# A change to a kernel

A Trainium2 kernel in raw Bass. Each change is traced through the code before it is run; then its result is given, and at the end why.

## The inputs

From the reference program:

~~~python
D_MODEL = 1024
BATCH = 1
SEQ = 512
DEPTH = 2
GRID_W = 64
CTX_LEN = 256
HEAD_DIM = 64
N_MIXERS = 4
GROUP_HEADS = D_MODEL // (N_MIXERS * HEAD_DIM)
GROUP_WIDTH = GROUP_HEADS * HEAD_DIM
KV_HEADS = GROUP_HEADS // 2
KV_WIDTH = KV_HEADS * HEAD_DIM
Q_BLOCK = 128
WINDOW = 128
ROPE_THETA = 10000.0
GLA_DK = HEAD_DIM // 2
GLA_KW = GROUP_HEADS * GLA_DK
GLA_GATE_RANK = 16
GLA_GATE_TAU = 16.0
GLA_CHUNK = 64
MLSTM_CHUNK = 64
D_FF = 4 * D_MODEL
N_MOD = 6
EPS = 1e-6
NEG = -1e30
IN_SPLITS = (GROUP_WIDTH, KV_WIDTH, KV_WIDTH,
             GROUP_WIDTH, KV_WIDTH, KV_WIDTH,
             GLA_KW, GLA_KW, GROUP_WIDTH, GROUP_WIDTH, 2 * GLA_GATE_RANK,
             GROUP_WIDTH, GROUP_WIDTH, GROUP_WIDTH, GROUP_WIDTH,
             2 * GROUP_HEADS, 2 * GROUP_HEADS)
IN_WIDTH = sum(IN_SPLITS)
kernel_name = 'hybrid_parallel_heads_dit_block'
_drawn_inputs = setup_inputs
def setup_inputs(seed: int = 0) -> dict:
    key = jax.random.key(seed)
    ks = jax.random.split(key, 24)
    f32 = jnp.float32
    nrm = lambda k, shape, s: jax.random.normal(k, shape, f32) * s
    D = D_MODEL
    return {
        'x': nrm(ks[0], (BATCH, SEQ, D), 1.0),
        'c': nrm(ks[1], (BATCH, D), 1.0),
        'ctx': nrm(ks[2], (BATCH, CTX_LEN, D), 1.0),
        'c_ctx': nrm(ks[3], (D,), 1.0),
        'w_mod': nrm(ks[4], (DEPTH, D, N_MOD * D), 0.5 * D ** -0.5),
        'b_mod': nrm(ks[5], (DEPTH, N_MOD * D), 0.02),
        'g_norm1': 1.0 + nrm(ks[6], (DEPTH, D), 0.02),
        'g_norm2': 1.0 + nrm(ks[7], (DEPTH, D), 0.02),
        'w_in': nrm(ks[8], (DEPTH, D, IN_WIDTH), D ** -0.5),
        'g_q_a': 1.0 + nrm(ks[9], (DEPTH, HEAD_DIM), 0.02),
        'g_k_a': 1.0 + nrm(ks[10], (DEPTH, HEAD_DIM), 0.02),
        'g_q_b': 1.0 + nrm(ks[11], (DEPTH, HEAD_DIM), 0.02),
        'g_k_b': 1.0 + nrm(ks[12], (DEPTH, HEAD_DIM), 0.02),
        'sink_b': nrm(ks[13], (DEPTH, GROUP_HEADS), 0.5),
        'w_gla_gate': nrm(ks[14], (DEPTH, 2, GLA_GATE_RANK, GLA_KW), GLA_GATE_RANK ** -0.5),
        'b_gla_gate': nrm(ks[15], (DEPTH, 2, GLA_KW), 0.1),
        'g_gla_out': 1.0 + nrm(ks[16], (DEPTH, HEAD_DIM), 0.02),
        'b_mlstm_i': nrm(ks[17], (DEPTH, 2, GROUP_HEADS), 0.1),
        'b_mlstm_f': 3.0 + nrm(ks[18], (DEPTH, 2, GROUP_HEADS), 0.5),
        'g_mlstm_out': 1.0 + nrm(ks[19], (DEPTH, HEAD_DIM), 0.02),
        'w_out': nrm(ks[20], (DEPTH, D, D), D ** -0.5),
        'w_mlp1': nrm(ks[21], (DEPTH, D, D_FF), D ** -0.5),
        'w_mlp2': nrm(ks[22], (DEPTH, D_FF, D), D_FF ** -0.5),
    }
def setup_inputs(seed=0):
    import zlib
    import numpy as np
    out = dict(_drawn_inputs(seed))
    spreads = {}
    factors = {'g_norm1': 6.718,
     'g_norm2': 4.381,
     'g_q_a': 8.0,
     'g_k_a': 8.0,
     'g_q_b': 8.0,
     'g_k_b': 8.0,
     'sink_b': 8.0,
     'b_gla_gate': 8.0,
     'g_gla_out': 8.0,
     'b_mlstm_i': 64.0,
     'g_mlstm_out': 64.0}
    for name, (base, spread) in spreads.items():
        noise = np.random.default_rng([zlib.crc32(name.encode()), seed]).standard_normal(out[name].shape)
        drawn = base * np.exp(spread * noise) if base else spread * noise
        out[name] = __import__('jax').numpy.asarray(drawn.astype(out[name].dtype))
    for name, factor in factors.items():
        out[name] = (out[name] * factor).astype(out[name].dtype)
    return out
~~~

## The kernel

This version passes the check below. Parts that the changes do not touch are left out, as marked.

~~~python
import numpy as np
import concourse.bass as bass
from concourse import mybir
F32 = mybir.dt.float32
F32R = mybir.dt.float32r
BF16 = mybir.dt.bfloat16
U8 = mybir.dt.uint8
ALU = mybir.AluOpType
ACT = mybir.ActivationFunctionType
AX_X = mybir.AxisListType.X
P = 128
D_MODEL = 1024
SEQ = 512
CTX = 256
T = SEQ + CTX
DEPTH = 2
GRID_W = 64
HD = 64
KD = D_MODEL // P
TILES = T // P
LAT_TILES = SEQ // P
GLA_DK = 32
GATE_RANK = 16
GLA_TAU = 16.0
# ... lines 25 to 30 left out
IN_SLOTS = 12
OUT_SLOTS = D_MODEL // WC
QUARTERS = 4
BLOCKS = 4
PROJ = IN_SLOTS + OUT_SLOTS
# ... lines 36 to 38 left out
FEATS = 13
# ... lines 40 to 69 left out
ORDER = ((4, 5, 0, 1, 2, 3), (5, 4, 3, 2, 1, 0))
LEVELS = (64, 32, 16, 8, 4, 2, 1)
C_IDENT, C_BLOCK, C_SWAP = 0, P, 2 * P
C_COS = 3 * P
# ... lines 74 to 80 stand in the diff
C_ALL = C_RIGHT + P
V_C = 0
# ... lines 83 to 95 left out
    def add(self, k=1):
        self.n += k
        return self.at(0)
# ... lines 99 to 109 left out
def build(nc, x_in, ctx_in, w_big, w_mod, vecs, consts, gla_gate, rows, out):
    def place(name, off, shape, dt=F32):
        return nc.alloc_sbuf_tensor_at(name, [P] + list(shape), dt, offset=off)
    base = (nc.sbuf_base + 63) // 64 * 64
    cur = [base]
    def keep(name, shape, dt=F32):
        size = int(np.prod(shape)) * {F32: 4, F32R: 4, BF16: 2, U8: 1}[dt]
        off = cur[0]
        cur[0] += (size + 31) // 32 * 32
        return place(name, off, shape, dt)
    RX = cur[0]
# ... lines 121 to 126 left out
    cst = keep("cst", [C_KEEP])
    ones = keep("ones", [1])
    lmask = keep("lmask", [8, P], U8)
    ident_b = keep("ident_b", [P], BF16)
    m_left = keep("m_left", [P], BF16)
# ... lines 132 to 137 stand in the diff
    modt = [modall[:, l * 2 * 48:(l + 1) * 2 * 48] for l in range(DEPTH)]
    gs = keep("gs", [KD, 2])
    mod_acc_at = cur[0]
    mod_part = keep("mod_part", [WC])
    csw = keep("csw", [KD, 32])
    wg = keep("wg", [2, P])
# ... lines 144 to 156 left out
    dcb = keep("dcb", [4, TILES])
    col = keep("col", [TILES, 2, 4, 4])
    ident = cst[:, C_IDENT:C_IDENT + P]
    block = cst[:, C_BLOCK:C_BLOCK + P]
    swap = cst[:, C_SWAP:C_SWAP + P]
    cos = cst[:, C_COS:C_COS + SEQ]
    sin = cst[:, C_SIN:C_SIN + SEQ]
# ... lines 164 to 169 stand in the diff
    RU = RS + KD * TB
    RV = RU + 16 * TB
    END = RV + 6 * 260 * 4 + 6 * 256 * 4 + 6 * 512 * 4
    assert END <= nc.sbuf_usable_end, (END, nc.sbuf_usable_end)
    h_hi = place("h_hi", RH, [KD, T], F32R)
    h_lo = place("h_lo", RS, [KD, T], F32R)
# ... lines 176 to 189 left out
    ft = [None] * FEATS
    v_ab = place("v_ab", RU + 6 * TB, [TILES, 256])
    for i in range(6):
        ft[i] = place(f"ft{i}", RU + i * TB, [T])
    for i in range(6, FEATS):
        ft[i] = place(f"ft{i}", RU + (i + 2) * TB, [T])
    SPARE = RU + 15 * TB
    vd1 = place("vd1", RV, [TILES, 4, 65])
# ... lines 198 to 238 left out
    st = [place(f"st{i}", RX + 5 * TB + i * 2048, [SEQ]) for i in range(2)]
# ... lines 240 to 246 left out
    ktc = [place(f"ktc{d}", RU + d * TB, [T]) for d in range(2)]
    r1 = place("r1", RU + 4 * TB, [T])
    r2 = place("r2", RU + 5 * TB, [T])
    lsf = place("lsf", SPARE, [T])
    bb = [place(f"bb{d}", RU + (6 + d) * TB, [T]) for d in range(2)]
    eqk = [place(f"eqk{b}", RV + 6 * 516 * 4 + b * 2 * TB, [2, T]) for b in range(2)]
# ... lines 253 to 259 stand in the diff
    o += 8192
    vw = place("vw", o, [2, 4, 65])
    o += 2080
    t1 = place("t1", o, [2, 4, 65])
    t2 = place("t2", o + 2080, [2, 4, 65])
    hh = place("hh", o + 4160, [2, 4, 64])
    cst_d = place("cst_d", o + 6208, [2, 2, 2, 65])
    dd = place("dd", o + 8288, [2, 4])
    rd = place("rd", o + 8320, [2, 4])
# ... lines 269 to 272 left out
    ps = nc.alloc_psum_tensor("ps", [P, 4096], F32)
# ... lines 274 to 280 left out
    def bank(b, a=0, n=512):
        return ps[:, b * 512 + a:b * 512 + a + n]
    def heads_of(nt):
        return ps[:, 2048:4096].rearrange("p (h c) -> p h c", h=4)[:, :, 0:nt * P]
    def pair(g, a=0, n=1024):
        return bank(2 * (g % 2), a, n)
    S = {}
    def sem(name):
        if name not in S:
            S[name] = nc.alloc_semaphore(name)
        return S[name]
    def tile_landed(name):
        return sem(f"tile_landed{('11', '12', '21', '22').index(name)}")
    def cols(j, n=1):
        return slice(j * P, (j + n) * P)
    def bc(ap, n):
        return ap.unsqueeze(2).to_broadcast([ap.shape[0], ap.shape[1], n])
# ... lines 298 to 332 left out
    def key_span(m, j):
# ... lines 334 to 341 left out
        if j > 0:
            masks.append((m_left, lo))
# ... lines 344 to 349 stand in the diff
        return sem("w_landed"), 16 * (w + 1)
    def slot_done(w):
        l = min(w // PROJ, 1)
        s_ = w - PROJ * l
        return l * (2 * PROJ - 1 + 2 * PHASES * QUARTERS) + 2 * (s_ + 1) - (1 if s_ >= 1 else 0)
# ... lines 355 to 381 left out
    def n_q(l):
        return T if l < DEPTH - 1 else SEQ
# ... lines 384 to 405 left out
    with blk:
# ... lines 407 to 497 left out
                        sp.wait_ge(sem("big_done"), big1(q_before, P_before, 1))
# ... lines 499 to 503 left out
                    sp.wait_ge(sem("big_done"), slot_done(w0 + IN_SLOTS))
# ... lines 505 to 540 left out
                sp.wait_ge(sem("big_done"), slot_done(w0 + IN_SLOTS))
# ... lines 542 to 572 left out
                        sp.wait_ge(sem("big_done"), bigs.at(2 * op_user_before(P_) + 2 + 2 * PHASES * ahead))
# ... lines 574 to 656 left out
        def _(gp):
# ... lines 658 to 669 left out
            def T_(name):
                return c.setdefault(name, Tally())
            def gla_step(l, q):
# ... lines 673 to 689 left out
                elif 0 <= x < 12:
                    li = (x - 1) // 2 + 2
                    if li >= 3:
                        gp.wait_ge(sem("lev_done"), 16 * l + 2 * (li - 1))
# ... lines 694 to 701 left out
            def finish_c(l):
                nj = n_q(l) // P
                yc = y_c[:, 0:nj, :]
                gp.wait_ge(sem("yc_ready"), TILES * l + nj)
                gp.wait_ge(sem("oc_done"), TILES * l + nj)
                nc.gpsimd.tensor_tensor(sq_c[:, 0:nj, :], yc, yc, ALU.mult).then_inc(sem("sqc_ready"), 1)
                gp.wait_ge(sem("gate_ready"), 2 * l + 1)
                gp.wait_ge(sem("sqc_ready"), 2 * l + 1)
                nc.gpsimd.tensor_tensor(yc, yc, ro[:, 0:nj, 0:256], ALU.mult).then_inc(sem("sqc_ready"), 1)
                gp.wait_ge(sem("sqc_ready"), 2 * (l + 1))
# ... lines 712 to 717 stand in the diff
                    gp.wait_ge(sem("y_hi"), 8 * l + k + 1)
                    nc.gpsimd.tensor_tensor(yT_lo[:, k, 0:n], yT_ab[:, k, 0:n], yT_hi[:, k, 0:n].bitcast(F32),
                                            ALU.subtract).then_inc(sem("yab_lo"), 1)
            for l in range(DEPTH):
                if l == 1:
                    low(l * PROJ + 1, 0)
                    gp.wait_ge(sem("h_ready"), KD + 6)
# ... lines 725 to 730 stand in the diff
        def _(act):
            big = Tally()
            w_n = Tally()
            c = {}
            def T_(name):
                return c.setdefault(name, Tally())
            def split_hi(w, i=None):
# ... lines 738 to 740 left out
                if i is not None:
                    act.wait_ge(land, i * 64 + n)
                    act.wait_ge(sem("big_done"), i * 16 + slot_done(w - 2))
                else:
                    act.wait_ge(land, n)
                    if PROJ <= w < PROJ + 2:
                        act.wait_ge(sem("big_done"), slot_done(PROJ - 1) + 2 * PHASES * QUARTERS - 2 * (PROJ + 1 - w))
                    elif w >= 2:
                        act.wait_ge(sem("big_done"), slot_done(w - 2))
                nc.scalar.activation(w_hi[w % 2][:], raw[0][:], ACT.Copy).then_inc(sem("hi_ready"), 1)
            stage_n = [0]
            def stage_end():
                act.drain().then_inc(sem("stage_done"), 1)
                stage_n[0] += 3
                act.wait_ge(sem("stage_done"), stage_n[0])
            own = Tally()
            def step(ins):
                ins.then_inc(sem("act_step"), 1)
                act.wait_ge(sem("act_step"), own.add())
# ... lines 760 to 762 left out
            nc.scalar.activation(cs[:, :, 1], vcol[0][:, V_CC:V_CC + KD], ACT.Exp,
                                 scale=-1.0).then_inc(sem("c_exp"), 1)
# ... lines 765 to 783 left out
            def norm_mlp(l, n_t, high_w):
# ... lines 785 to 788 left out
                for th in range(2):
                    at = slice(th * h, (th + 1) * h)
                    step(nc.scalar.activation(tmp[3][:, at], bank(4, th * h, h), ACT.Ln, bias=eps[:, 0:1],
                                              scale=1.0 / D_MODEL))
                    nc.scalar.activation(tmp[3][:, at], tmp[3][:, at], ACT.Exp,
                                         scale=-0.5).then_inc(sem("rstd_ready"), 1)
# ... lines 795 to 898 left out
                    act.wait_ge(sem("r_raw"), l + 1)
# ... lines 900 to 971 left out
            def in_proj(l):
                scale = {6: GLA_DK ** -0.5, 10: HD ** -0.5, 11: HD ** -0.5}
                pending = None
                for s in range(IN_SLOTS):
                    for m in range(2):
# ... lines 977 to 986 left out
                        if (s, m) in FEAT_OF:
                            f, g = FEAT_OF[s, m], group_of(s, m)
                            n = n_q(l) if f in Q_FEATS else T
                            act.wait_ge(sem("big_done"), big.at(0))
# ... lines 991 to 993 left out
                            else:
                                ins = nc.scalar.activation(ft[f][:, 0:n], pair(g, 0, n), ACT.Copy,
                                                           scale=scale.get(f, 1.0))
# ... lines 997 to 1000 left out
            def attention(l):
# ... lines 1002 to 1005 left out
                act.wait_ge(sem("big_done"), big.at(0))
# ... lines 1007 to 1014 left out
                def evac(u):
# ... lines 1016 to 1027 left out
                    nc.scalar.activation(probT[u % 2][:, 8:8 + n_lat, :], bank(6, 0, n_lat * P).rearrange(
                        "p (k t) -> p k t", t=P), ACT.Copy).then_inc(sem("eb_ready"), 1)
                for u, (m, j, p) in enumerate(pairs):
# ... lines 1031 to 1043 left out
                    if u == GATE_U + 2:
                        act.wait_ge(sem("msc_ready"), l + 1)
                        rsqrt_mean(ms_c[:, 0:n_q(l) // P * 4]).then_inc(sem("rstdc_ready"), 1)
                evac(n - 1)
                T_("nba").add(n), T_("nbb").add(n), T_("trc").add(n), T_("pv").add(n)
# ... lines 1049 to 1076 stand in the diff
                def high(k, src, ready):
                    act.wait_ge(*ready)
                    nc.scalar.activation(yT_hi[:, k, 0:n], src, ACT.Copy).then_inc(sem("y_hi"), 1)
                stage = (sem("stage_done"), stage_n[0])
# ... lines 1081 to 1100 left out
                    act.wait_ge(sem("big_done"), big1(q, P_ - 2, c_ if P_ < A_PHASES else 1))
                elif q > 0:
                    act.wait_ge(sem("big_done"), big1(q - 1, A_PHASES + B_SLOTS - 2 + P_, 1))
                else:
                    act.wait_ge(sem("big_done"), slot_done(2 * PROJ - 2 + P_))
# ... lines 1106 to 1109 left out
                        act.wait_ge(sem("big_done"), big1(0, P_ - 3, 1))
# ... lines 1111 to 1123 left out
                        act.wait_ge(sem("big_done"), big1(q, P_, c_))
# ... lines 1125 to 1127 left out
                        act.wait_ge(sem("big_done"), big1(q, P_, c_))
# ... lines 1129 to 1159 left out
                act.wait_ge(sem("big_done"), big.at(2 * (P_ - 2) + c_ + 1))
                nc.scalar.activation(chunk(w_hi[r], c_), src, ACT.Copy).then_inc(sem("mw_hi"), 1)
            def mlp_quarter(l, n_t, first, last, norm_next=False):
# ... lines 1163 to 1166 left out
                    act.wait_ge(sem("big_done"), big.at(2 * u + 2))
# ... lines 1168 to 1188 left out
                        act.wait_ge(sem("big_done"), big.at(2 * P_ + c_ + 1))
# ... lines 1190 to 1192 left out
                            act.wait_ge(sem("big_done"), big.at(2 * P_ + c_ + 1))
# ... lines 1194 to 1225 left out
                if norm_next:
                    split_hi(PROJ)
                    square_x(13, 0)
                    rstd(slice(HALF, T), bank(5, 0, HALF))
# ... lines 1230 to 1236 stand in the diff
                if l == 0:
                    T_("acc").add(TILES)
                    split_hi(0)
                norm(l, 1, T, x_total)
# ... lines 1241 to 1248 left out
                for s in range(OUT_SLOTS):
# ... lines 1250 to 1252 left out
                    elif s == 2 and l == 0:
                        act.wait_ge(sem("big_done"), slot_done(w0 + IN_SLOTS + 2))
# ... lines 1255 to 1295 left out
        def _(dve):
            c = {}
            def T_(name):
                return c.setdefault(name, Tally())
            big = Tally()
            own = Tally()
            def step(ins):
                ins.then_inc(sem("dve_step"), 1)
                dve.wait_ge(sem("dve_step"), own.add())
            stage_n = [0]
            def stage_end():
                dve.drain().then_inc(sem("stage_done"), 1)
                stage_n[0] += 3
                dve.wait_ge(sem("stage_done"), stage_n[0])
# ... lines 1310 to 1324 left out
            def make_masks():
                dve.wait_ge(sem("masks_landed"), 16)
# ... lines 1327 to 1332 stand in the diff
                v.tensor_scalar(p_before[:], cload[:, C_RIGHT - C_KEEP:C_RIGHT - C_KEEP + P], BIG, None, ALU.mult)
            mod_n = Tally()
            sum_n = Tally()
            def mod_out(s, i=None, src=bank(6, 0, 4)):
# ... lines 1337 to 1345 left out
                v.tensor_tensor(a.rearrange("p (m c) -> p m c", c=2), src.rearrange("p (m c) -> p m c", c=2),
                                bc(b, 2), ALU.add).then_inc(sem("mod_out"), 1)
# ... lines 1348 to 1440 left out
            def in_proj(l):
                pending = None
                for s in range(IN_SLOTS):
                    for m in range(2):
# ... lines 1445 to 1458 left out
                                tokens(l, s, m)
# ... lines 1460 to 1466 stand in the diff
                j0, n = token_tiles(l, s, m)
                src = pair(g, 0, n * 256).rearrange("p (j c) -> p j c", j=n)
                if s == VAB_SLOT:
                    dve.wait_ge(sem("qe_ready"), 2 * (l + 1))
                    dst = v_ab[:, j0:j0 + n, :]
# ... lines 1472 to 1479 left out
            def gla_step(l, q):
# ... lines 1481 to 1495 left out
                elif q == 13:
# ... lines 1497 to 1499 left out
                    for d in range(2):
                        v.tensor_copy(dex[:, d, :], ends[d])
                        last = v.tensor_tensor(ex[:, d, :].rearrange("p (j t) -> p j t", t=P), bc(ends[d], P),
# ... lines 1503 to 1525 left out
                elif 0 <= x < 16:
# ... lines 1527 to 1533 left out
                    if x == 3:
                        dve.wait_ge(sem("snap_ready"), 5 * (l + 1))
                        st = snap[:].rearrange("p d j (h c) -> p (d j) h c", c=64)
# ... lines 1537 to 1614 left out
            def mlstm_gates(l, part):
                gates = ft[12]
                R, F = slice(0, 36), slice(64, 100)
# ... lines 1618 to 1628 left out
                elif part == 1:
# ... lines 1630 to 1634 left out
                    for j in range(TILES):
                        f0, f1 = gates[64:68, cols(j)], gates[96:100, cols(j)][:, ::-1]
                        v.tensor_tensor_scan(f0, one, f0, 0.0, ALU.mult, ALU.add)
                        last = v.tensor_tensor_scan(f1, one1, f1, 0.0, ALU.mult, ALU.add)
                    step(last)
                elif part in (2, 3):
                    if part == 2:
                        step(v.tensor_tensor(r1[R, :], gates[R, :], gates[F, :], ALU.subtract))
                    for s in range(TILES // 2 * (part - 2), TILES // 2 * (part - 1)):
                        for d in range(2):
# ... lines 1645 to 1649 left out
                            last = v.tensor_tensor_scan(m_, a_, a_, mp[r, j:j + 1], ALU.max, ALU.max)
                        step(last)
                        if s < TILES - 1:
                            for d in range(2):
# ... lines 1654 to 1657 left out
                                last = v.tensor_tensor(mp[r, jn:jn + 1], gates[f, e:e + 1], gates[r, e:e + 1], ALU.add)
                            step(last)
                if part == 3:
                    v.tensor_copy(mend[0:4, :], tt(gates[0:4, :])[:, :, P - 1])
                    step(v.tensor_copy(mend[32:36, :], tt(gates[32:36, :])[:, :, 0]))
                    v.tensor_tensor(tt(r1[64:100, :]), tt(r1[R, :]), bc(mend[R, :], P), ALU.subtract)
# ... lines 1664 to 1669 stand in the diff
                step(v.tensor_copy(gqk[:, 1:4:2], g4[:, 1:4:2]))
                v.tensor_scalar(nsink[:], rowc[:, 0:4], -1.0, None, ALU.mult)
            def turned(l, i):
                if i == 0:
                    dve.wait_ge(sem("oc_done"), TILES * l + n_q(l) // P)
# ... lines 1675 to 1680 left out
                v.tensor_tensor(rt[i % 3][:], rt[i % 3][:], st[i % 2][:], ALU.add).then_inc(sem("turned"), 1)
# ... lines 1682 to 1691 left out
            def attention(l):
# ... lines 1693 to 1736 left out
                for u in range(n + 2):
# ... lines 1738 to 1749 left out
                    if u == GATE_U:
                        nj = n_q(l) // P
                        dve.wait_ge(sem("sqc_ready"), 2 * l + 1)
                        v.tensor_reduce(ms_c[:, 0:nj * 4], sq_c[:, 0:nj, :].rearrange("p j (h c) -> p (j h) c", c=64),
                                        AX_X, ALU.add).then_inc(sem("msc_ready"), 1)
                    if u == GATE_U + 2:
                        dve.wait_ge(sem("sigmoid_ready"), 3 * (l + 1))
# ... lines 1757 to 1807 stand in the diff
                            v.tensor_tensor(dst, dst, hh[:, d], ALU.add).then_inc(sem("yd_ready"), 1)
                        else:
# ... lines 1810 to 1816 stand in the diff
                yd = y_d[:, 0:nj, :]
                def low(k):
                    dve.wait_ge(sem("y_hi"), 8 * l + k + 1)
                    v.tensor_tensor(yT_lo[:, k, 0:n], bank(4 + 2 * (k % 2), 0, n),
                                    yT_hi[:, k, 0:n].bitcast(F32), ALU.subtract).then_inc(sem("y_lo"), 1)
# ... lines 1822 to 1827 left out
                yd = yd.rearrange("p j (h c) -> p (j h) c", c=64)
                v.tensor_tensor(yd, yd, bc(ms_d[:, 0:nj * 4], 64), ALU.mult).then_inc(sem("d_ready"), 1)
                for k in range(4, 8):
                    low(k)
            def residual(l, n_t, k, ga):
                mt = modt[l][:].rearrange("p (m c) -> p m c", c=2)
                dve.wait_ge(sem("big_done"), big.add())
# ... lines 1835 to 1892 left out
                        dve.wait_ge(sem("big_done"), big1(0, P_ - 3, 1))
# ... lines 1894 to 1913 left out
                    dve.wait_ge(sem("big_done"), big1(q, 0, 0))
# ... lines 1915 to 1934 left out
                    dve.wait_ge(sem("big_done"), big1(q, P_, c_))
# ... lines 1936 to 1943 left out
                    dve.wait_ge(sem("big_done"), big1(q, A_PHASES + g // 2, g % 2))
# ... lines 1945 to 2005 left out
                    dve.wait_ge(sem("big_done"), big.at(2 * u + 2))
# ... lines 2007 to 2056 left out
                    dve.wait_ge(sem("big_done"), big.at(2 * P_ + c_ + 1))
# ... lines 2058 to 2074 left out
                    dve.wait_ge(sem("big_done"), big.at(PHASES * part + 2 + c_ + 1))
# ... lines 2076 to 2252 left out
        def _(pe):
            c = {}
            def T_(name):
                return c.setdefault(name, Tally())
# ... lines 2257 to 2259 left out
                pe.drain().then_inc(sem("stage_done"), 1)
                stage_n[0] += 3
                pe.wait_ge(sem("stage_done"), stage_n[0])
# ... lines 2263 to 2327 left out
                            ins.then_inc(sem("big_done"), 1)
# ... lines 2329 to 2338 left out
                        ins.then_inc(sem("big_done"), 1)
# ... lines 2340 to 2502 left out
                            ins.then_inc(sem("big_done"), 1)
# ... lines 2504 to 2592 left out
                T_("exp").add(2 * n), T_("yab").add(n // 2), T_("ec").add(n)
            def mlstm(l):
# ... lines 2595 to 2655 stand in the diff
                    pe.wait_ge(sem("y_lo"), 4 * l + k - 5)
                at = 4 + 2 * (k % 2)
                for j in range(n_q(l) // P):
# ... lines 2659 to 2683 left out
                                    ins.then_inc(sem("big_done"), 1)
# ... lines 2685 to 2741 left out
                        ins.then_inc(sem("big_done"), 1)
# ... lines 2743 to 2755 left out
                        ins.then_inc(sem("big_done"), 1)
# ... lines 2757 to 2815 left out
                    ins.then_inc(sem("big_done"), 1)
# ... lines 2817 to 2894 left out
def _in_columns():
# ... lines 2896 to 2904 left out
    gates = -np.ones(P, dtype=np.int64)
# ... lines 2906 to 2917 left out
def _constants():
# ... lines 2919 to 2931 left out
    col = (t % GRID_W).astype(np.float32)
    ang = np.concatenate([row[:, None] * inv, col[:, None] * inv], axis=-1).astype(np.float32)
    idx = (p % HD) // 2
    c[:, C_COS:C_COS + SEQ] = np.cos(ang).T[idx]
    c[:, C_SIN:C_SIN + SEQ] = np.sin(ang).T[idx]
    for d in range(2):
# ... lines 2938 to 2945 stand in the diff
        same = (s_ // (2 * h)) == (t_ // (2 * h))
        c[:, C_LEVEL + (i + 1) * P:C_LEVEL + (i + 2) * P] = same & ((s_ // h) != (t_ // h))
# ... lines 2948 to 2989 left out
~~~

## The check

Each version is built for the chip and then run in the instruction-level simulator with its race detector on. The run must end, and the outputs must be finite and agree with the reference within bounds. A version can fail by a data race, a semaphore race, a deadlock, NaN or inf, wrong values, a read of memory that it has not written, or a refusal by the build. The simulator fills memory that was never written with NaN and refuses most reads of bytes that still belong to an earlier tile.

## Change 1, to the kernel above

~~~diff
--- before.py
+++ after.py
@@ -74,7 +74,8 @@
 C_SIN = C_COS + SEQ
 C_SEL = C_SIN + SEQ
 C_HM = C_SEL + 8
-C_KEEP = C_HM + 8
+C_GROUP = C_HM + 8
+C_KEEP = C_GROUP + 2
 C_LEVEL = C_KEEP
 C_LEFT = C_LEVEL + 8 * P
 C_RIGHT = C_LEFT + P
@@ -132,6 +133,7 @@
     m_right = keep("m_right", [P], BF16)
     p_after = keep("p_after", [P], BF16)
     p_before = keep("p_before", [P], BF16)
+    of_group = keep("of_group", [2], F32R)
     vcol = [keep("vcol0", [V_ALL]), keep("vcol1", [LV1])]
     cs = keep("cs", [KD, 2])
     modall = keep("modall", [DEPTH * 2 * 48])
@@ -164,6 +166,7 @@
     sel = cst[:, C_SEL:C_SEL + 8]
     hm8 = cst[:, C_HM:C_HM + 4]
     row2 = cst[:, C_HM + 4:C_HM + 6]
+    row4 = cst[:, C_HM + 4:C_HM + 8]
     TB = T * 4
     RH = cur[0]
     RS = RH + KD * TB
@@ -253,7 +256,8 @@
     sacc = place("sacc", RX, [4, T])
     snap = place("snap", RX + 4 * TB, [2, TILES, 256])
     qe = [ft[6], ft[7]]
-    qdb = place("qdb", RS, [4, T])
+    row_parts = place("row_parts", RU + 14 * TB, [T], F32R)
+    spread = [place("spread0", RH + 6 * TB, [3, 4, P], F32R), place("spread1", RU + 8 * TB, [3, 4, P], F32R)]
     ktd = place("ktd", RS + 4 * TB, [TILES, 256])
     o = RU
     wb = [place(f"wb{b}", o + b * 4096, [2, 4, P]) for b in range(2)]
@@ -344,6 +348,18 @@
         if j < LAT_TILES - 1:
             masks.append((m_right, 512 - P))
         return lo, list(range(k0, k1 + 1)) + [4, 5], masks
+    def reads(l, s):
+        return l == 0 or ORDER[0][s] < LAT_TILES
+    def out_n(l, s, d):
+        return 2 * TILES * l + 2 * (s - 2 * l) + d + 1
+    def inter_n(l, s, d):
+        return 2 * (TILES - 1) * l + 2 * (s - 1 - l) + d + 1
+    def step_n(l, s, d):
+        return 2 * (TILES - 1) * l + 2 * s + d + 1
+    def qk_of(d):
+        return ps[:, 2 * 512:4 * 512].rearrange("p (f a b t) -> p a b f t", f=2, a=2, b=2)[:, d]
+    def inflow_d(d):
+        return bank(4 + d, 260, 130).rearrange("p (b c) -> p b c", b=2)
     MLP_1 = 2 * PROJ
     N_W = MLP_1
     def landed(w):
@@ -712,6 +728,25 @@
                 gp.wait_ge(sem("rstdc_ready"), l + 1)
                 yc = yc.rearrange("p j (h c) -> p (j h) c", c=64)
                 nc.gpsimd.tensor_tensor(yc, yc, bc(ms_c[:, 0:nj * 4], 64), ALU.mult).then_inc(sem("c_ready"), 1)
+            def spread_rows(l):
+                gp.wait_ge(sem("rows_split"), l + 1)
+                gp.wait_ge(sem("big_done"), slot_done(l * PROJ + IN_SLOTS - 1))
+                for j in range(n_q(l) // P):
+                    if j == 3:
+                        gp.wait_ge(sem("msc_ready"), l + 1)
+                    ins = nc.gpsimd.tensor_tensor(spread[j // 3][:, j % 3], row_parts[:, cols(j)].bitcast(F32).unsqueeze(1)
+                                                  .to_broadcast([P, 4, P]), bc(row4, P), ALU.mult)
+                ins.then_inc(sem("spread_ready"), 1)
+            def weigh_values(l):
+                gp.wait_ge(sem("stage_done"), 3 * (2 * l + 1))
+                gp.wait_ge(sem("vd_ones"), l + 1)
+                for s in range(TILES - 1):
+                    for d in range(2):
+                        j = ORDER[d][s]
+                        if s >= 1:
+                            gp.wait_ge(sem("ud_done"), step_n(l, s - 1, d))
+                        nc.gpsimd.tensor_tensor(vw[:, d], vd1[:, j], bc(col[:, j, 0, 2 + d, :], 65),
+                                                ALU.mult).then_inc(sem("vw_ready"), 1)
             def low_ab(l):
                 n = n_q(l)
                 for k in range(4):
@@ -725,6 +760,8 @@
                 low(l * PROJ + 2, 1)
                 in_proj(l)
                 finish_c(l)
+                spread_rows(l)
+                weigh_values(l)
                 low_ab(l)
                 lows(l * PROJ + IN_SLOTS + 2, (l + 1) * PROJ)
         @blk.scalar
@@ -1049,28 +1086,35 @@
             def mlstm(l):
                 for a, n in ((0, 4), (4, 2)):
                     act.wait_ge(sem("kd_done"), T_("kd").add())
-                    nc.scalar.activation(ktd[:, a:a + n, :], pair(a // 4, 0, n * 256).rearrange(
+                    nc.scalar.activation(ktd[:, a:a + n, :], bank(4 + a // 2, 0, n * 256).rearrange(
                         "p (j c) -> p j c", j=n), ACT.Copy).then_inc(sem("ktd_ready"), 1)
-                for p_ in range(2):
-                    for hf in range(2):
-                        rr = slice(64 * hf, 64 * hf + 64)
-                        nc.scalar.activation(qdb[rr, 2 * p_ + hf, 0:n_q(l)], ft[8 + p_][rr, 0:n_q(l)],
-                                             ACT.Copy).then_inc(sem("qdb_ready"), 1)
-                k = 0
-                for s in range(TILES):
+                def decays(s):
                     for d in range(2):
                         j = ORDER[d][s]
-                        if l == DEPTH - 1 and j >= LAT_TILES:
-                            continue
-                        act.wait_ge(sem("mb_done"), T_("mb").add())
-                        if k >= 4:
-                            act.wait_ge(sem("num_done"), T_("num").n + k - 3)
+                        act.wait_ge(sem("mb_done"), out_n(l, s, d))
+                        if s >= 2 and reads(l, s - 2):
+                            act.wait_ge(sem("num_done"), out_n(l, s - 2, d))
                         for h in range(4):
                             ins = nc.scalar.activation(wb[s % 2][:, d, h, :], bank(d, h * P, P), ACT.Exp,
                                                        bias=col[:, j, 0, d, h:h + 1], scale=-1.0)
                         ins.then_inc(sem("w_ready"), 1)
-                        k += 1
-                T_("num").add(k)
+                def weigh_inter(s):
+                    for d in range(2):
+                        j = ORDER[d][s]
+                        act.wait_ge(sem("inter_done"), inter_n(l, s, d))
+                        if reads(l, s - 1):
+                            act.wait_ge(sem("yd_ready"), out_n(l, s - 1, d))
+                        for h in range(4):
+                            ins = nc.scalar.activation(t1[:, d, h, :], bank(6 + h % 2, (2 * d + h // 2) * 65, 65), ACT.Copy,
+                                                       scale=col[:, j, 1, d, h:h + 1])
+                        ins.then_inc(sem("inter_ready"), 1)
+                if reads(l, 0):
+                    decays(0)
+                for s in range(TILES):
+                    if s > 0 and reads(l, s):
+                        weigh_inter(s)
+                    if s + 1 < TILES and reads(l, s + 1):
+                        decays(s + 1)
             def finish(l):
                 n = n_q(l)
                 nj = n // P
@@ -1230,7 +1274,6 @@
                     square_x(13, 1)
                     T_("acc").add(6)
             x_total = 0
-            for l in range(DEPTH):            x_total = 0
             for l in range(DEPTH):
                 n_t = T if l == 0 else SEQ
                 w0 = l * PROJ
@@ -1327,6 +1370,7 @@
                 dve.wait_ge(sem("c_landed"), 48)
                 v.tensor_copy(lmask[:], cload[:, 0:8 * P].rearrange("p (a b) -> p a b", a=8))
                 v.tensor_copy(ident_b[:], ident)
+                v.tensor_copy(of_group[:], cst[:, C_GROUP:C_GROUP + 2])
                 v.tensor_scalar(m_left[:], cload[:, C_LEFT - C_KEEP:C_LEFT - C_KEEP + P], -BIG, None, ALU.mult)
                 v.tensor_scalar(m_right[:], cload[:, C_RIGHT - C_KEEP:C_RIGHT - C_KEEP + P], -BIG, None, ALU.mult)
                 v.tensor_scalar(p_after[:], cload[:, C_LEFT - C_KEEP:C_LEFT - C_KEEP + P], BIG, None, ALU.mult)
@@ -1460,7 +1504,7 @@
                         row_at(l, q)
                         gla_step(l, q + 1)
                         row_at(l, q + 1)
-                v.memset(vd1[:, :, :, 64:65], 1.0)
+                v.memset(vd1[:, :, :, 64:65], 1.0).then_inc(sem("vd_ones"), 1)
             def tokens(l, s, m):
                 g = group_of(s, m)
                 dve.wait_ge(sem("big_done"), big.at(0))
@@ -1664,6 +1708,11 @@
                     v.tensor_tensor(tt(r2[R, :]), bc(mp[R, :], P), tt(gates[R, :]), ALU.subtract)
                     v.scalar_tensor_tensor(r2[64:100, :], gates[F, :], -1.0, gates[R, :], ALU.mult, ALU.subtract)
                     v.tensor_tensor(dec[R, :], mp[R, :], mend[R, :], ALU.subtract).then_inc(sem("r_raw"), 1)
+                    dve.wait_ge(sem("r_raw"), l + 1)
+                    step(v.tensor_copy(row_parts[F, :], gates[R, :]))
+                    v.tensor_tensor(row_parts[R, :], gates[R, :], row_parts[F, :].bitcast(F32),
+                                    ALU.subtract).then_inc(sem("rows_split"), 1)
+                    dve.wait_ge(sem("rows_split"), l + 1)
             def gains(l):
                 g4 = lvec(l, LV_GQK, 4)
                 v.tensor_scalar(gqk[:, 0:4:2], g4[:, 0:4:2], HD ** -0.5, None, ALU.mult)
@@ -1757,51 +1806,47 @@
                         gate_gain(l, 1)
                 T_("sca").add(n), T_("scb").add(n), T_("pv").add(n), T_("exp").add(2 * n), T_("trc").add(n)
             def mlstm(l):
-                for h in range(4):
-                    a = 64 - 64 * (h % 2)
-                    v.memset(qdb[a:a + 64, h, 0:n_q(l)], 0.0)
-                v.memset(cst_d[:], 0.0).then_inc(sem("qdb_zero"), 1)
-                dve.wait_ge(sem("qdb_zero"), l + 1)
                 seen = set()
                 for s in range(TILES):
                     cur_, nxt = s % 2, (s + 1) % 2
+                    if reads(l, s):
+                        for d in range(2):
+                            dve.wait_ge(sem("w_ready"), out_n(l, s, d))
+                            dve.wait_ge(sem("qk_done"), out_n(l, s, d))
+                            w = wb[s % 2][:, d].rearrange("p (b f) t -> p b f t", f=2)
+                            v.tensor_tensor(w, w, qk_of(d), ALU.mult).then_inc(sem("p_ready"), 1)
+                    if s < TILES - 1:
+                        for d in range(2):
+                            j = ORDER[d][s]
+                            dve.wait_ge(sem("ud_done"), step_n(l, s, d))
+                            if s == 0:
+                                last = v.tensor_copy(cst_d[:, d, nxt], inflow_d(d))
+                            else:
+                                dve.wait_ge(sem("state_ready"), step_n(l, s - 1, d))
+                                for p_ in range(2):
+                                    last = v.scalar_tensor_tensor(
+                                        cst_d[:, d, nxt, p_, :], cst_d[:, d, cur_, p_, :], dcb[:, 2 * d + p_, j:j + 1],
+                                        inflow_d(d)[:, p_], ALU.mult, ALU.add)
+                            last.then_inc(sem("state_ready"), 1)
+                    if not reads(l, s):
+                        continue
+                    for d in range(2):
+                        dve.wait_ge(sem("num_done"), out_n(l, s, d))
+                        intra = bank(4 + d, 0, 260).rearrange("p (h c) -> p h c", h=4)
+                        if s == 0:
+                            last = v.tensor_copy(t2[:, d], intra)
+                        else:
+                            dve.wait_ge(sem("inter_ready"), inter_n(l, s, d))
+                            last = v.tensor_tensor(t2[:, d], t1[:, d], intra, ALU.add)
+                    step(last)
+                    j0, j1 = ORDER[0][s], ORDER[1][s]
+                    a, b = 8 * j0 + 6, 8 * j1 + 7
+                    floor = col[:].rearrange("p j x y h -> p (j x y) h")[:, a:b + (1 if b > a else -1):b - a, :]
+                    step(v.scalar_tensor_tensor(dd[:], t2[:, :, :, 64], -1.0, t2[:, :, :, 64], ALU.mult, ALU.max))
+                    step(v.tensor_tensor(dd[:], dd[:], floor, ALU.max))
+                    step(v.reciprocal(rd[:], dd[:]))
                     for d in range(2):
                         j = ORDER[d][s]
-                        if s < TILES - 1:
-                            if s >= 1:
-                                dve.wait_ge(sem("ud_done"), T_("udv").add())
-                            v.tensor_tensor(vw[:, d], vd1[:, j], bc(col[:, j, 0, 2 + d, :], 65),
-                                            ALU.mult).then_inc(sem("vw_ready"), 1)
-                    if s == TILES - 1:
-                        T_("udv").add(2)
-                    outs = [d for d in range(2) if not (l == DEPTH - 1 and ORDER[d][s] >= LAT_TILES)]
-                    for d in outs:
-                        dve.wait_ge(sem("w_ready"), T_("w").add())
-                        dve.wait_ge(sem("qk_done"), T_("qkd").add())
-                        v.tensor_tensor(wb[s % 2][:, d], wb[s % 2][:, d],
-                                        bank(2 + d).rearrange("p (h t) -> p h t", h=4),
-                                        ALU.mult).then_inc(sem("p_ready"), 1)
-                    for d in range(2):
-                        j = ORDER[d][s]
-                        if s < TILES - 1:
-                            dve.wait_ge(sem("ud_done"), T_("ud").add())
-                            for p_ in range(2):
-                                last = v.scalar_tensor_tensor(
-                                    cst_d[:, d, nxt, p_, :], cst_d[:, d, cur_, p_, :], dcb[:, 2 * d + p_, j:j + 1],
-                                    bank(d, p_ * 65, 65), ALU.mult, ALU.add)
-                            last.then_inc(sem("state_ready"), 1)
-                            dve.wait_ge(sem("state_ready"), T_("st").add())
-                    for d in outs:
-                        j = ORDER[d][s]
-                        dve.wait_ge(sem("num_done"), T_("num").add())
-                        inter = bank(6 + d, 0, 260).rearrange("p (h c) -> p h c", h=4)
-                        intra = bank(4 + d, 0, 260).rearrange("p (h c) -> p h c", h=4)
-                        step(v.tensor_tensor(t1[:, d], inter, bc(col[:, j, 1, d, :], 65), ALU.mult))
-                        step(v.tensor_tensor(t2[:, d], t1[:, d], intra, ALU.add))
-                        step(v.scalar_tensor_tensor(dd[:, d, :], t2[:, d, :, 64], -1.0, t2[:, d, :, 64],
-                                                    ALU.mult, ALU.max))
-                        step(v.tensor_tensor(dd[:, d, :], dd[:, d, :], col[:, j, 1, 2 + d, :], ALU.max))
-                        step(v.reciprocal(rd[:, d, :], dd[:, d, :]))
                         dst = y_d[:, j, :].rearrange("p (h c) -> p h c", h=4)
                         if j in seen:
                             step(v.tensor_tensor(hh[:, d], t2[:, d, :, 0:64], bc(rd[:, d, :], 64), ALU.mult))
@@ -1810,7 +1855,7 @@
                             seen.add(j)
                             v.tensor_tensor(dst, t2[:, d, :, 0:64], bc(rd[:, d, :], 64),
                                             ALU.mult).then_inc(sem("yd_ready"), 1)
-                        dve.wait_ge(sem("yd_ready"), T_("yd").add())
+                    dve.wait_ge(sem("yd_ready"), out_n(l, s, 1))
             def finish(l):
                 n = n_q(l)
                 nj = n // P
@@ -2595,61 +2640,79 @@
                 for a, n in ((0, 4), (4, 2)):
                     for j in range(a, a + n):
                         for p_ in range(2):
-                            ins = nc.tensor.transpose(pair(a // 4, (j - a) * 256 + p_ * P, P),
+                            ins = nc.tensor.transpose(bank(4 + j // 2, j % 2 * 256 + p_ * P, P),
                                                       ft[10 + p_][:, cols(j)], ident)
                     ins.then_inc(sem("kd_done"), 1)
-                pe.wait_ge(sem("ktd_ready"), T_("ktd").add(2))
-                pe.wait_ge(sem("qdb_ready"), T_("qdb").add(4))
-                pe.wait_ge(sem("qdb_zero"), l + 1)
-                st0 = T_("st").n
-                for s in range(TILES):
-                    cur_ = s % 2
-                    outs = [d for d in range(2) if not (l == DEPTH - 1 and ORDER[d][s] >= LAT_TILES)]
-                    if s >= 1:
-                        pe.wait_ge(sem("state_ready"), st0 + 2 * s)
-                    for d in outs:
+                def rows_out(s):
+                    for d in range(2):
                         j = ORDER[d][s]
                         mk = (p_after, p_before)[d]
+                        if s >= 1 and reads(l, s - 1):
+                            pe.wait_ge(sem("w_ready"), out_n(l, s - 1, d))
                         mm(bank(d), ident_b[:], mk[:].unsqueeze(1).to_broadcast([P, 4, P]), start=True, stop=False)
+                        mm(bank(d), of_group[:, d:d + 1].to_broadcast([P, P]), spread[j // 3][:, j % 3],
+                           start=False, stop=True).then_inc(sem("mb_done"), 1)
+                def query_key(s):
+                    for d in range(2):
+                        j = ORDER[d][s]
+                        if s >= 1 and reads(l, s - 1):
+                            pe.wait_ge(sem("p_ready"), out_n(l, s - 1, d))
+                        for p_ in range(2):
+                            for hf in range(2):
+                                r = slice(64 * hf, 64 * hf + 64)
+                                ins = mm(bank(2 + hf, (2 * d + p_) * P, P), ft[10 + p_][r, cols(j)],
+                                         ft[8 + p_][r, cols(j)], start=True, stop=True)
+                        ins.then_inc(sem("qk_done"), 1)
+                def inflow(s):
+                    for d in range(2):
+                        j = ORDER[d][s]
+                        pe.wait_ge(sem("vw_ready"), step_n(l, s, d))
+                        if s >= 1:
+                            pe.wait_ge(sem("state_ready"), step_n(l, s - 1, d))
                         for h in range(4):
-                            ins = mm(bank(d, h * P, P), sel[:, 4 * d + h:4 * d + h + 1].to_broadcast([P, P]),
-                                     ft[12][:, cols(j)], start=False, stop=(h == 3))
-                        ins.then_inc(sem("mb_done"), 1)
-                        if T_("pk").n >= 1:
-                            pe.wait_ge(sem("p_ready"), T_("pr").n)
+                            hf = h % 2
+                            a = (4 + d) * 512 + 260 + (h // 2) * 65
+                            ins = mm(ps[64 * hf:64 * hf + 64, a:a + 65], ktd[:, j, h * 64:h * 64 + 64],
+                                     vw[:, d, h, :], start=True, stop=True)
+                        ins.then_inc(sem("ud_done"), 1)
+                def inter(s):
+                    for d in range(2):
+                        j = ORDER[d][s]
+                        pe.wait_ge(sem("state_ready"), step_n(l, s - 1, d))
+                        if s > 1 and reads(l, s - 1):
+                            pe.wait_ge(sem("inter_ready"), inter_n(l, s - 1, d))
                         for p_ in range(2):
-                            ins = mm(bank(2 + d, p_ * 256, 256), ft[10 + p_][:, cols(j)],
-                                     qdb[:, 2 * p_:2 * p_ + 2, cols(j)], start=True, stop=True)
-                        ins.then_inc(sem("qk_done"), 1)
-                    if s < TILES - 1:
-                        for d in range(2):
-                            j = ORDER[d][s]
-                            pe.wait_ge(sem("vw_ready"), T_("vw").add())
-                            if d in outs:
-                                pe.wait_ge(sem("w_ready"), T_("w").add())
-                            for h in range(4):
-                                hf = h % 2
-                                a = d * 512 + (h // 2) * 65
-                                ins = mm(ps[64 * hf:64 * hf + 64, a:a + 65], ktd[:, j, h * 64:h * 64 + 64],
-                                         vw[:, d, h, :], start=True, stop=True)
-                            ins.then_inc(sem("ud_done"), 1)
-                    else:
-                        T_("w").add(len(outs))
-                    for d in outs:
+                            for hf in range(2):
+                                r = slice(64 * hf, 64 * hf + 64)
+                                ins = mm(bank(6 + hf, (2 * d + p_) * 65, 65), ft[8 + p_][r, cols(j)],
+                                         cst_d[r, d, s % 2, p_, :], start=True, stop=True)
+                        ins.then_inc(sem("inter_done"), 1)
+                def intra(s):
+                    for d in range(2):
                         j = ORDER[d][s]
-                        pe.wait_ge(sem("p_ready"), T_("pr").add())
-                        if T_("ydn").n >= 2:
-                            pe.wait_ge(sem("yd_ready"), T_("ydn").n - 1)
-                        T_("ydn").add()
-                        T_("pk").add()
-                        for h in range(4):
-                            mm(bank(6 + d, h * 65, 65), qdb[:, h, cols(j)], cst_d[:, d, cur_, h // 2, :],
-                               start=True, stop=True)
+                        pe.wait_ge(sem("p_ready"), out_n(l, s, d))
+                        if s >= 1 and reads(l, s - 1):
+                            pe.wait_ge(sem("yd_ready"), out_n(l, s - 1, d))
                         for h in range(4):
                             ins = mm(bank(4 + d, h * 65, 65), wb[s % 2][:, d, h, :], vd1[:, j, h, :],
                                      start=True, stop=True)
                         ins.then_inc(sem("num_done"), 1)
-                T_("st").add(2 * (TILES - 1))
+                pe.wait_ge(sem("spread_ready"), l + 1)
+                if reads(l, 0):
+                    rows_out(0)
+                    query_key(0)
+                pe.wait_ge(sem("ktd_ready"), 2 * (l + 1))
+                for s in range(TILES):
+                    if s < TILES - 1:
+                        inflow(s)
+                    if s > 0 and reads(l, s):
+                        inter(s)
+                    if s + 1 < TILES and reads(l, s + 1):
+                        rows_out(s + 1)
+                    if reads(l, s):
+                        intra(s)
+                    if s + 1 < TILES and reads(l, s + 1):
+                        query_key(s + 1)
             def turn_out(l, k, y, ready):
                 pe.wait_ge(*ready)
                 if k >= 6:
@@ -2938,8 +3001,10 @@
         for h in range(4):
             c[32 * d + h, C_SEL + 4 * d + h] = 1.0
             c[32 * h:32 * h + 32, C_HM + h] = 1.0
-    for i in range(2):
+    for i in range(4):
         c[:, C_HM + 4 + i] = p % 32 == i
+    for d in range(2):
+        c[:, C_GROUP + d] = p // 32 % 2 == d
     s_, t_ = p[:, None], p[None, :]
     c[:, C_LEVEL:C_LEVEL + P] = np.eye(P)
     for i, h in enumerate(LEVELS):
~~~

### Trace

1. Hunks in order.
- Constants: `C_GROUP` adds two kept columns, and later constants shift by 2.
- `of_group` is kept as F32R, and `row4` views four C_HM columns.
- `qdb` goes. `row_parts` sits at RU+14·TB, and `spread` at RH+6·TB and RU+8·TB.
- Count helpers are added, with PSUM views `qk_of` (banks 2, 3) and `inflow_d` (bank 4+d, columns 260-389).
- Pool gains `spread_rows` and `weigh_values`.
- ACT: `ktd` comes from banks 4-6, then `decays` and `weigh_inter` (banks 6, 7 into `t1`). A no-op loop line goes.
- DVE: `of_group` copy, `vd_ones`, row split, new `mlstm`.
- PE: `rows_out`, `query_key`, `inflow`, `inter`, `intra`.
- Host constants: four row columns and two group columns.

2. Space. `C_KEEP` was 384+1024+16 = 1424, now 1426: 5696 bytes become 5704, rounded to 5728. `of_group` takes 32. Growth is 64 bytes. The total cannot be formed because placements are left out.

3. Row split. `ft[12]` is at RU+(12+2)·TB, so `row_parts` aliases `gates`. Does the copy into F (64..99) destroy something still needed? The last printed reader of `gates[F]` is the `r2[64:100]` operation, and `dve.wait_ge(sem("r_raw"), l + 1)` follows a later DVE operation, whose queue the Trainium skill's PSUM page calls strict FIFO. The copy is stepped before the subtraction. High parts land at 64+32d+h and low parts at 32d+h. `row4` picks p%32==h and `of_group` picks p//32%2==d, which sums exactly the high and low parts for d. Values agree with the old `sel` product.

4. `spread`. Each half is 3·4·128·4 = 6144 bytes = 2·TB. The first ends at RS and covers h_hi k=6,7; `slot_done(l * PROJ + IN_SLOTS - 1)` covers the input projection. The second covers ft[6], ft[7], and the `msc_ready` wait precedes j=3. Other tenants of RH are in left-out lines. PE waits `spread_ready` before `rows_out(0)`.

5. Counts. l=0: `out_n` runs 1..12. l=1 starts at s=2 with 12+0+0+1 = 13 and ends at 20. `inter_n` is 1..10, then 11..18. `step_n` is 1..10, then 11..20. Increments per (s,d) match each: `vw_ready`, `ud_done` and `state_ready` ten a layer, `inter_done` ten then eight.

6. Cycle check. At s=1, l=0, PE does inflow(1), inter(1), rows_out(2), intra(1), query_key(2). rows_out(2) needs w_ready 3, 4, from ACT decays(1), queued before weigh_inter(1). intra(1) needs p_ready 3, from DVE after qk_done 3, already issued. weigh_inter(1) needs yd_ready 1, from step 0. At l=1, s=0,1 only carry state, and rows_out(2) comes at s=1. At s=5 there is no inflow. No cycle appears.

7. SBUF reuse. `wb[s % 2]` waits on num_done of s-2. `t1` waits on yd_ready of s-1. `vw[:, d]` waits on ud_done of s-1. `cst_d` at nxt was read by inter(s-1), ahead of inflow(s) on PE, and matmuls complete in program order, so ud_done(s) covers it. The s=0 copy replaces the removed zeroing: s=0 outputs skip inter and s=1 reads slot 1, just written.

8. Shapes. `qk_of(d)` has strides b=128, f=512, t=1, and h = 2b+f agrees with `bank(2 + hf, (2 * d + p_) * P, P)`. Floor at s=0: j0=4, a=38; j1=5, b=47, slice 38:48:9 gives 38, 47. At s=1: a=46, b=39, step -7, stop 38 gives 46, 39. At s=5: a=30, b=7, step -23, stop 6. All equal 8j+6+d. Row tiles 0 and 64 write separate banks (2/3 and 6/7), so two row tiles never share one.

9. Banks across engines. `bank(4 + d)` now holds intra at 0-259 and inflow at 260-389. Is PE intra(s,d) ordered against DVE's read of `inflow_d(d)`? Intra waits `p_ready` out_n(l,s,d) and `yd_ready` out_n(l,s-1,d). DVE raises both p_ready values first and reads `inflow_d(0)` right after. At l=0, s=0: p_ready reaches 1, then 2; PE may write bank 4 columns 0-259 while DVE copies bank 4 columns 260-389. PE waits on no state_ready between inflow(0) and intra(0), and DVE reads without num_done. No line orders the pair, and both become ready on the same event.

10. Does it recur? At s=1, intra(1) waits p_ready 3 and yd_ready 1 while DVE's `scalar_tensor_tensor` reads bank 4. inflow(s+1,d) waits vw_ready and state_ready(s,d), neither implying that DVE's later `t2` read of bank 4+d finished. The s=4 step repeats the first pair.

11. Banks 6, 7. inter(s) for d=0 raises `inter_done`; ACT reads columns 0-129 while PE writes d=1 into columns 130-259 of the same banks, waiting only on `state_ready` and an older `inter_ready`. For banks 2, 3, DVE takes d=0 on qk_done(s,0) while PE may still write d=1. In the other direction, query_key(s+1) follows intra(s), which waits p_ready(s,1), so that side closes.

12. Are disjoint columns enough? The Trainium skill's PSUM page says a TensorE write and another engine's read in one bank and quadrant at the same time collide even with disjoint columns, with wrong reads. The removed code gave each direction whole banks: inflow in bank d behind w_ready, intra in 4+d, inter in 6+d. The byte ranges themselves are disjoint, so a detector tracking only bytes would accept this.

13. Weighing. Values, counts and the wait graph hold. The first exposed place is PE intra(0) against DVE's state copy in bank 4, then inter against `weigh_inter` in banks 6, 7. These are forecast as an unordered PSUM bank conflict; the doubt is whether disjoint columns of one bank are counted.

Verdict before the run: it fails with a data race (chance of passing: 45 in 100).

### Result

The version read memory that it had not written, or went out of bounds.

~~~text
RuntimeError: Attempt to read data for sbuf tensor row_parts_208 (id: 165) accessed memory that's potentially conflicting with
  - ft12_137 (line 113, 
~~~

## Trying a fix

The message refuses a read of `row_parts` whose bytes still belong to `ft12`; the text is cut before any address. `ft[12]` stands at RU + (12+2)·TB, and change 1 puts `row_parts` at RU + 14·TB, the same bytes. The split writes `row_parts` only on F (partitions 64 to 99) and R (0 to 35). `spread_rows` on Pool then reads `row_parts[:, cols(j)]` on all 128, so 36 to 63 and 100 to 127 are still `ft12`'s. A zero in `row4` does not spare them the read. One repair is to give every partition to `row_parts`. Splitting halves of 64 does so with the same two operations; a write starting at 36 would be a separate awkward range. The printed `spread` and `cst_d` reads follow full writes.

~~~diff
--- before.py
+++ after.py
@@ -1710,6 +1710,6 @@
                     v.tensor_tensor(dec[R, :], mp[R, :], mend[R, :], ALU.subtract).then_inc(sem("r_raw"), 1)
                     dve.wait_ge(sem("r_raw"), l + 1)
-                    step(v.tensor_copy(row_parts[F, :], gates[R, :]))
-                    v.tensor_tensor(row_parts[R, :], gates[R, :], row_parts[F, :].bitcast(F32),
+                    step(v.tensor_copy(row_parts[64:128, :], gates[0:64, :]))
+                    v.tensor_tensor(row_parts[0:64, :], gates[0:64, :], row_parts[64:128, :].bitcast(F32),
                                     ALU.subtract).then_inc(sem("rows_split"), 1)
                     dve.wait_ge(sem("rows_split"), l + 1)
~~~

The copy gives partitions 64 to 127 to `row_parts` and the subtraction gives it 0 to 63, so Pool's full read finds its own bytes. The added source rows 36 to 63 were already read by the old `sel` product, so they should be finite, and `row4` zeroes them and their images at 100 to 127. No count or space changes. The main risk is a later fault: an ordering in left-out lines or the shared PSUM banks of steps 9 to 11. Chance of passing: 66 in 100.

The patched version failed with a data race.

~~~text
PsumBankConflict: PSUM bank conflict (core 0): DVE READ(ps) and the earlier PE WRITE(ps) both use PSUM bank 2, partitions 0-31, and nothing orders them: the earlier instruction is PE instruction #2423 and engine DVE is only synchronized with PE instructions through #2420. Two engines may not access one 2048-byte PSUM bank within the same 32-partition quadrant at the same time, reads included and whether or not their bytes overlap (here partitions 0-127 on PE and 0-127 on DVE): the bank is one single-ported RAM per partition and the hardware does not arbitrate. On trn2 the NEFF runs to completion and NRT reports TRAINIUM_NC_ERROR_TYPE_PSUM_COLLISION (NRT_EXEC_COMPLETED_WITH_ERR, code 1004), a colliding read can return corrupted data and a colliding Activation or DVE write is mostly dropped; measured for every pairing of a PE write, an Activation read or write and a DVE read or write in one block, clean across quadrants and across banks. Order the two with a semaphore wait, or put them on different banks. (neuron-cc's scheduler fences such pairs, in a pass concourse does not run; Tile 
~~~

### A second try, on top of the first

The refused read of `row_parts` is gone; the fault it hid shows: the bank 2 pair of step 11. For d=1 `query_key` writes banks 2 and 3 again, four products after the #2420 that DVE is ordered behind; #2423 is the third, in bank 2. DVE reads d=0 on its own `qk_done`. Change 1 split these banks by hf, not d. The message is cut after its remedy. The same slip stands at `weigh_inter` against `inter` for d=1, and at `inter(s)` for d=0 against ACT's d=1 read. In bank 4+d it stands at `intra(s)` against the `inflow_d` read and at `inflow(s)` against the earlier `t2` read. Each needs a wait for the other engine's last access. Present semaphores carry them all, and moving banks finds none free.

~~~diff
--- before.py
+++ after.py
@@ -1102,5 +1102,5 @@
                     for d in range(2):
                         j = ORDER[d][s]
-                        act.wait_ge(sem("inter_done"), inter_n(l, s, d))
+                        act.wait_ge(sem("inter_done"), inter_n(l, s, 1))
                         if reads(l, s - 1):
                             act.wait_ge(sem("yd_ready"), out_n(l, s - 1, d))
@@ -1813,5 +1813,5 @@
                         for d in range(2):
                             dve.wait_ge(sem("w_ready"), out_n(l, s, d))
-                            dve.wait_ge(sem("qk_done"), out_n(l, s, d))
+                            dve.wait_ge(sem("qk_done"), out_n(l, s, 1))
                             w = wb[s % 2][:, d].rearrange("p (b f) t -> p b f t", f=2)
                             v.tensor_tensor(w, w, qk_of(d), ALU.mult).then_inc(sem("p_ready"), 1)
@@ -2668,4 +2668,6 @@
                         j = ORDER[d][s]
                         pe.wait_ge(sem("vw_ready"), step_n(l, s, d))
+                        if s >= 1 and reads(l, s - 1):
+                            pe.wait_ge(sem("yd_ready"), out_n(l, s - 1, d))
                         if s >= 1:
                             pe.wait_ge(sem("state_ready"), step_n(l, s - 1, d))
@@ -2681,5 +2683,5 @@
                         pe.wait_ge(sem("state_ready"), step_n(l, s - 1, d))
                         if s > 1 and reads(l, s - 1):
-                            pe.wait_ge(sem("inter_ready"), inter_n(l, s - 1, d))
+                            pe.wait_ge(sem("inter_ready"), inter_n(l, s - 1, 1))
                         for p_ in range(2):
                             for hf in range(2):
@@ -2692,4 +2694,6 @@
                         j = ORDER[d][s]
                         pe.wait_ge(sem("p_ready"), out_n(l, s, d))
+                        if s < TILES - 1:
+                            pe.wait_ge(sem("state_ready"), step_n(l, s, d))
                         if s >= 1 and reads(l, s - 1):
                             pe.wait_ge(sem("yd_ready"), out_n(l, s - 1, d))
~~~

Every access to banks 2 to 7 in the printed loop now follows the other engine's last one. No cycle appears: `intra(s)` waits on a state fed by the earlier `inflow(s)`, `inflow(s)` on outputs fed by `intra(s-1)`, and the d=1 waits on work needing nothing later. Counts keep their formulas; in the second layer `reads` skips waits for outputs that do not exist. What may still fail lies at the stage edges or in left-out tenants of `spread`. Chance of passing: 77 in 100.

The patched version passed the check.

The check reports neither fault any more, and the patched version was not run on a chip. The bank waits remove real conflicts. The wider split settles ownership: the products stay the same as long as the masked rows are finite, and it rests on left-out lines both for that and for no later reader of the old `ft[12]` rows, though the passing run found neither at fault. The bank waits ran together, so none but the `qk_done` one answers a reported pair. `inflow` is ordered more than needed: `yd_ready` comes after the floor, reciprocal and output work, while the bank is free once `t2` is written. An increment on each `t2` write would suffice.

## Why change 1 failed

Two rules decide the case. The check refuses most reads of bytes that still belong to an earlier tile, Pool's `tensor_tensor` read here among them, whatever the values are worth. The Trainium skill's PSUM page forbids two engines one bank and quadrant at the same time, disjoint columns included.

Before the change, the old kernel read `ft[12][:, cols(j)]` under the name that wrote it. It also gave each direction its own banks: query-key products in 2+d, inter products in 6+d and intra products in 4+d. The state inflow used bank d. So work on d=1 did not enter a bank where d=0 was still being read. The change splits banks 2, 3, 6 and 7 by hf and puts inflow beside intra in bank 4+d, while the waits still count per direction.

On a chip the first gap looks harmless by the code. `row4` is 1 only where p % 32 < 4, which never holds within the unwritten rows, so they are multiplied by 0. The old kernel fed all partitions of `ft[12]` to a matmul with zero weights in `sel` and passed, so those bytes are very likely finite. The bank fault is real there: the reads can return wrong data. A chip run: not run.

The trace in hindsight. Step 3 went wrong. It noted that `row_parts` aliases `gates` and traced where the high and low parts land, but only for the useful rows. It did not compare the written slices with the span of `row_parts[:, cols(j)]`. `R, F = slice(0, 36), slice(64, 100)` and `.to_broadcast([P, 4, P])` were both printed; 28 partitions in each half have no writer under the new name. The zero mask settles the values, not the ownership. Step 4 then checked the `spread` placement and the waits, not this read.

Steps 9 to 12 hold, and the doubt in step 13 is answered: disjoint columns of one bank do count. The second run confirms the pair that step 11 gives for banks 2 and 3. Step 13 left that pair out of its forecast and ranked bank 4 first, though `query_key(0)` is issued before `inflow(0)`. The other pairs were closed in the patched version without a run that showed each alone.

To carry over. When a change places a new tensor over an old one, compare the partitions written under the new name with those of its widest read, even if a zero mask discards the difference. When it regroups PSUM banks, recheck each wait between two engines by bank and 32-partition quadrant, not by direction or column.
